# A change to a kernel

A Trainium2 kernel in Tile. Each change is traced through the code before it is run; then its result is given, and at the end why.

## The inputs

From the reference program:

~~~python
D_MODEL = 1024
BATCH = 1
SEQ = 1024
DEPTH = 1
DEC_BATCH = 8
DEC_SEQ = 4
PAST_LEN = 1024
PAGE_SIZE = 128
MIX_WIDTH = D_MODEL
ATTN_WIDTH = MIX_WIDTH // 2
CONV_WIDTH = MIX_WIDTH - ATTN_WIDTH
HEAD_DIM = 64
N_DIFF_HEADS = ATTN_WIDTH // (2 * HEAD_DIM)
CONV_KERNEL = 31
D_FF = ((8 * D_MODEL // 3 + 127) // 128) * 128
FFN_KERNEL = 3
Q_BLOCK = 128
LN_EPS = 1e-5
ALPHA = (2 * DEPTH) ** 0.25
BETA = (8 * DEPTH) ** -0.25
IN_COLS = 3 * ATTN_WIDTH + 2 * CONV_WIDTH
kernel_name = 'hymba_diffattn_conformer_convffn_deepnorm_step'
_first_inputs = setup_inputs
_narrow_inputs = setup_inputs
~~~

The reference program's inputs, by name, type and shape:

~~~text
x_prompt: float32 [1, 1024, 1024]
x_sample: float32 [8, 4, 1024]
c_prompt: float32 [1, 1024]
c_sample: float32 [8, 1024]
cache_k: float32 [1, 80, 128, 8, 64]
cache_v: float32 [1, 80, 128, 4, 128]
page_table: int32 [8, 8]
state_conv: float32 [1, 8, 30, 512]
state_ffn: float32 [1, 8, 2, 5632]
ln_emb_g: float32 [1024]
ln_emb_b: float32 [1024]
w_ada: float32 [1, 1024, 6144]
b_ada: float32 [1, 6144]
w_in: float32 [1, 1024, 2560]
lambda_q1: float32 [1, 64]
lambda_k1: float32 [1, 64]
lambda_q2: float32 [1, 64]
lambda_k2: float32 [1, 64]
subln_g: float32 [1, 128]
conv_w: float32 [1, 31, 512]
conv_b: float32 [1, 512]
conv_ln_g: float32 [1, 512]
conv_ln_b: float32 [1, 512]
w_out: float32 [1, 1024, 1024]
ln1_g: float32 [1, 1024]
ln1_b: float32 [1, 1024]
w_up: float32 [1, 1024, 5632]
ffn_conv_w: float32 [1, 3, 5632]
ffn_conv_b: float32 [1, 5632]
w_down: float32 [1, 2816, 1024]
ln2_g: float32 [1, 1024]
ln2_b: float32 [1, 1024]
~~~

## The kernel

This version passes the check below. Parts that the changes do not touch are left out, as marked.

~~~python
import math
from contextlib import ExitStack
import numpy as np
import concourse.bass as bass
import concourse.tile as tile
from concourse import mybir
from concourse.bass import ds
F32 = mybir.dt.float32
F32R = mybir.dt.float32r
I32 = mybir.dt.int32
AF = mybir.ActivationFunctionType
ALU = mybir.AluOpType
AX = mybir.AxisListType
D = 1024
KD = D // 128
SEQ = 1024
NSEQ = 8
QS = 4
NS = NSEQ * QS
T = SEQ + NS
NCH = 3
CH = T // NCH
PAST = 1024
NPG = PAST // 128
NPHYS = 80
H = 4
HD = 64
AW = 512
CW = 512
CK = 31
# ... lines 31 to 36 stand in the diff
SLOPES = [2.0 ** (-2 * (h + 1)) for h in range(H)]
MASKED = -1.0e30
PRM = {}
_n = 0
for _name, _w in (("lne_g", 8), ("lne_b", 8), ("b_ada", 48), ("conv_w", 4 * CK), ("conv_b", 4), ("cln_g", 4),
                  ("cln_b", 4), ("ln1_g", 8), ("ln1_b", 8), ("fw", 44 * 3), ("fb", 44), ("ln2_g", 8), ("ln2_b", 8),
                  ("subg", 1)):
    PRM[_name] = (_n, _w)
    _n += _w
NPRM = _n
def prompt_cols(c):
    return CH if c < NCH - 1 else CH - NS
# ... lines 49 to 54 stand in the diff
        psA = ex.enter_context(tc.tile_pool(name="psA", bufs=2, space=bass.MemoryType.PSUM))
        psB = ex.enter_context(tc.tile_pool(name="psB", bufs=4, space=bass.MemoryType.PSUM))
        def tA():
            return psA.tile([128, 2, 512], F32, tag="A", name="psa")
        def tB():
            return psB.tile([128, 1, 512], F32, tag="B", name="psb")
        cst = cpool.tile([128, 148], F32, name="cst")
        nc.sync.dma_start(cst, io["cst"])
        ident = cst[:, 0:128]
        sel = cst[:, 128:144]
        row_sl, row_nsl, row_a, row_b = (cst[:, 144 + i:145 + i] for i in range(4))
        csil = cpool.tile([128, KD, 32], F32, name="csil")
# ... lines 67 to 69 left out
        def P(name, i=0, n=1):
            o, w = PRM[name]
            return prm[:, o + i:o + i + n]
        ones_d = cpool.tile([128, 128], F32, name="ones_d")
        nc.vector.memset(ones_d, 1.0 / D)
        ones_c = cpool.tile([128, 128], F32, name="ones_c")
# ... lines 76 to 80 left out
        mod = cpool.tile([128, 48, 9], F32, name="mod")
        fst = cpool.tile([128, 44, 9, 2], F32, name="fst")
        alph = cpool.tile([128, 32], F32, name="alph")
        G1 = cpool.tile([128, 8, 9], F32, name="G1")
        B1 = cpool.tile([128, 8, 9], F32, name="B1")
        G2 = cpool.tile([128, 8, 9], F32, name="G2")
        B2 = cpool.tile([128, 8, 9], F32, name="B2")
        kdram = dpool.tile([H, 2, 128, SEQ], F32, name="kdram")
        qdram = dpool.tile([H, 2, 128, SEQ], F32, name="qdram")
# ... lines 90 to 108 stand in the diff
                nc.tensor.matmul(ps, lhsT=wh, rhs=xh, start=(i == 0), stop=False)
                nc.tensor.matmul(ps, lhsT=wh, rhs=xl, start=False, stop=False)
                nc.tensor.matmul(ps, lhsT=wl, rhs=xh, start=False, stop=(i == n - 1))
        def gemm8(w, hh, hl):
            ps = tB()
            mm3(ps[:, 0, :CH], [(w[0][:, k, :], w[1][:, k, :], hh[:, k, :], hl[:, k, :]) for k in range(KD)])
            return ps
        def rstd(pool, var, shape):
            y = pool.tile(shape, F32, tag="rs_y", name="rs_y")
            nc.scalar.activation(y, var, AF.Abs_reciprocal_sqrt, bias=eps[:, 0:1])
            t = pool.tile(shape, F32, tag="rs_t", name="rs_t")
            nc.vector.scalar_tensor_tensor(t, var, EPS, y, op0=ALU.add, op1=ALU.mult)
# ... lines 121 to 182 stand in the diff
        Vn = pvpool.tile([128, AW], F32, name="Vn")
        qb = pvpool.tile([128, H, NSEQ, 32], F32, name="qb")
        kn = pvpool.tile([128, H, 128], F32, name="kn")
        nc.gpsimd.memset(Vn, 0.0)
        nc.gpsimd.memset(qb, 0.0)
        nc.gpsimd.memset(kn, 0.0)
        pb = ExitStack()
        hpool = pb.enter_context(tc.tile_pool(name="hp", bufs=1, side="right", reuse_waits="tile"))
# ... lines 191 to 254 stand in the diff
                    o = st[:, c * CH:(c + 1) * CH]
                    if which == "q":
# ... lines 257 to 262 stand in the diff
                    hi = bpool.tile([128, SEQ], F32R, tag="qkhi", name="qkhi", bufs=1)
                    lo = bpool.tile([128, SEQ], F32R, tag="qklo", name="qklo", bufs=1)
                    nc.vector.tensor_copy(hi, st[:, :SEQ])
                    nc.gpsimd.tensor_tensor(lo, st[:, :SEQ], hi.bitcast(F32), op=ALU.subtract)
                    dst = kdram if which == "k" else qdram
                    nc.sync.dma_start(dst[h, 0], hi.bitcast(F32))
# ... lines 269 to 275 left out
                if which == "v":
                    for kt4 in range(2):
                        ps = tB()
                        for j in range(4):
                            kt = kt4 * 4 + j
                            nc.tensor.transpose(ps[:, 0, j * 128:(j + 1) * 128], st[:, kt * 128:(kt + 1) * 128], ident)
                        nc.scalar.copy(V[:, kt4 * 4:kt4 * 4 + 4, h * 128:(h + 1) * 128],
                                       ps[:, 0, :].rearrange("p (j e) -> p j e", j=4))
# ... lines 284 to 297 stand in the diff
            dtab = pc.tile([128, SEQ], F32, name="dtab", bufs=1)
            nc.sync.dma_start(dtab, io["dtab"])
            stab = pc.tile([128, PAST], F32, name="stab", bufs=1)
            nc.sync.dma_start(stab, io["stab"])
            ntab = pc.tile([128, 156], F32, name="ntab", bufs=1)
            nc.sync.dma_start(ntab, io["ntab"])
            pts = pc.tile([1, NSEQ * NPG], I32, name="pts", bufs=1)
# ... lines 305 to 308 left out
            for i in range(2):
                nc.vector.tensor_tensor(lq[:, 2 * i, :], lq[:, 2 * i, :], lq[:, 2 * i + 1, :], op=ALU.mult)
                nc.vector.tensor_reduce(ls[:, i:i + 1], lq[:, 2 * i, :], axis=AX.X, op=ALU.add)
            nc.scalar.activation(ls[:, 0:2], ls[:, 0:2], AF.Exp)
            nc.vector.tensor_tensor(ls[:, 2:3], ls[:, 0:1], ls[:, 1:2], op=ALU.subtract)
            lam2 = pc.tile([128, 2], F32, name="lam2", bufs=1)
            nc.vector.memset(lam2[:, 0:1], 1.0)
# ... lines 316 to 459 stand in the diff
                nc.scalar.activation(sq, oT[:, :, cs], AF.Square)
                for g in range(2):
                    ps = tA()
                    for i in range(2):
# ... lines 464 to 471 stand in the diff
                    nc.scalar.copy(ch[:, 4 * i:4 * i + 4, :], src[:, :, cs])
# ... lines 473 to 497 stand in the diff
            nc.sync.dma_start(stf, io["stf"])
            npl = prompt_cols(NCH - 1)
            for f0 in range(0, KF, FG):
# ... lines 501 to 507 stand in the diff
                        us = pf.tile([128, NSEQ, 2 + QS], F32, tag=f"us{i}", name=f"us{i}")
                        nc.gpsimd.memset(up[:, 0:2], 0.0)
                        nc.gpsimd.tensor_scalar(us[:, :, 0:2], stf[:, m], 1.0, None, op0=ALU.mult)
                        ups.append(up)
                        uss.append(us)
                    ah = pf.tile([128, NCH, CH], F32R, tag="ah", name="ah", bufs=3)
                    al = pf.tile([128, NCH, CH], F32R, tag="al", name="al", bufs=3)
                    for c in range(NCH):
                        npc = prompt_cols(c)
                        ts = []
                        for i, m in enumerate(ms):
                            ps = gemm8(ws[i], *h2[c])
                            up, us = ups[i], uss[i]
# ... lines 521 to 536 left out
                        g = pf.tile([128, CH], F32, tag="g", name="g")
                        nc.scalar.activation(g, ts[0], AF.Silu)
                        nc.vector.tensor_tensor(g, g, ts[1], op=ALU.mult)
                        nc.scalar.copy(ah[:, c, :], g)
                        nc.gpsimd.tensor_tensor(al[:, c, :], g, ah[:, c, :].bitcast(F32), op=ALU.subtract)
# ... lines 542 to 548 stand in the diff
                        ps = tB()
                        mm3(ps[:, 0, :CH], [(w[0][:, m, :], w[1][:, m, :], ah[:, c, :], al[:, c, :])
                                            for ah, al, w in group])
                        residual(nc, pf, accs[c][:, m, :], ps[:, 0, :], mod[:, 40 + m, :], npc)
            nc.sync.dma_start(io["ffnT"], fst)
        with tc.tile_pool(name="pg", bufs=2, reuse_waits="tile") as pg:
            yTv = io["yT"].rearrange("(k p) t -> p k t", p=128)
# ... lines 556 to 562 stand in the diff
                nc.sync.dma_start(yTv[:, :, c * CH:(c + 1) * CH], sq)
def residual(nc, pool, x, ps, gate, npc):
    nc.vector.scalar_tensor_tensor(x[:, :npc], ps[:, :npc], gate[:, 0:1], x[:, :npc], op0=ALU.mult, op1=ALU.add)
    if npc < CH:
        t = pool.tile([128, NSEQ, QS], F32, tag="rt", name="rt")
# ... lines 568 to 584 left out
    dtab = np.where(dist >= 0, -dist, MASKED).astype(np.float32)
    q = np.where(p % 32 < 8, p % 4, 0)
    stab = -(PAST + q - np.arange(PAST)[None, :]).astype(np.float32)
    ntab = np.full((128, 156), MASKED, np.float32)
# ... lines 589 to 605 left out
    a["w_in"] = wtiles(i["w_in"][0])
    a["w_out"] = wtiles(i["w_out"][0])
    a["w_up"] = wtiles(i["w_up"][0])
# ... lines 609 to 647 left out
    io = {}
    for n, v in arrays.items():
        io[n] = nc.dram_tensor(n, v.shape, mybir.dt.from_np(v.dtype), kind="ExternalInput").ap()
    for n, s in OUTS.items():
        io[n] = nc.dram_tensor(n, s, F32, kind="ExternalOutput").ap()
# ... lines 653 to 656 left out
~~~

## The check

Each version is built for the chip and then run in the instruction-level simulator with its race detector on. The run must end, and the outputs must be finite and agree with the reference within bounds. A version can fail by a data race, a semaphore race, a deadlock, NaN or inf, wrong values, a read of memory that it has not written, or a refusal by the build. The simulator fills memory that was never written with NaN and refuses most reads of bytes that still belong to an earlier tile. Tile gives a tile its slot at its first write; tiles of one tag take their slots in the order in which the code first writes them, while other ready work may be reordered; a deadlock over slots is found when the kernel is built. The race detector takes semaphore waits and drains, with what follows from them, as order. Queue order serves between TensorE's matmuls and transposes, except in the row-tile case below; on another engine it does not order a compute instruction's write after an earlier compute instruction's read, whatever the distance. It also counts as data races, when nothing orders them, two engines on one PSUM bank and 32-partition quadrant, reads included; two matmuls from different row tiles of one tiling mode into one bank and quadrant; and two Pool instructions in which different Q7 cores both read or both write the same 16 partitions, the cores being counted from each operand's start partition. A wait on an engine's compute instruction covers its earlier compute instructions. Most reads of SBUF or PSUM bytes last written under another tensor's name are refused, padding included.

## Change 1, to the kernel above

~~~diff
--- before.py
+++ after.py
@@ -31,6 +31,8 @@
 FF = 2816
 KF = FF // 128
 FG = 2
+WAHEAD = 2
+MANUAL = True
 ALPHA = 2.0 ** 0.25
 EPS = 1e-5
 LINIT = 0.8 - 0.6 * math.exp(-0.3 * 0)
@@ -49,6 +51,8 @@
 def body(tc, nc, io):
     ex = ExitStack()
     with ex:
+        if MANUAL:
+            ex.enter_context(tc.manual_schedule())
         cpool = ex.enter_context(tc.tile_pool(name="const", bufs=1))
         wpool = ex.enter_context(tc.tile_pool(name="wring", bufs=3, side="right"))
         dpool = ex.enter_context(tc.tile_pool(name="dram", bufs=1, space=bass.MemoryType.DRAM))
@@ -90,19 +94,27 @@
         xnd = dpool.tile([NCH, 128, KD, CH], F32, name="xnd")
         nc.vector.tensor_scalar(alph[:, 0:16], P("lne_g", 0, 16), ALPHA, None, op0=ALU.mult)
         nc.vector.tensor_scalar(alph[:, 16:32], P("ln1_g", 0, 16), ALPHA, None, op0=ALU.mult)
-        nw = [0]
-        def load_w(src):
-            st = wpool.tile([128, KD, 128], F32, tag="wst", name="wst")
-            nc.sync.dma_start(st, src)
-            hi = wpool.tile([128, KD, 128], F32R, tag="whi", name="whi")
-            lo = wpool.tile([128, KD, 128], F32R, tag="wlo", name="wlo")
-            nw[0] += 1
-            if nw[0] % 2:
+        wsrc = [io["w_in"][m] for t in range(4) for m in (16 + t, 12 + t)]
+        wsrc += [io["w_in"][m + h] for h in range(H) for m in (4, 0, 8)]
+        wsrc += [io["w_out"][m] for c in range(NCH) for m in range(KD)]
+        for f0 in range(0, KF, FG):
+            wsrc += [io["w_up"][m] for f in range(f0, f0 + FG) for m in (f, KF + f)]
+            wsrc += [io["w_down"][f] for f in range(f0, f0 + FG)]
+        wpos = [0, []]
+        def prefetch_w(n):
+            while wsrc and len(wpos[1]) < n:
+                st = wpool.tile([128, KD, 128], F32, tag="wst", name="wst")
+                nc.sync.dma_start(st, wsrc.pop(0))
+                hi = wpool.tile([128, KD, 128], F32R, tag="whi", name="whi")
+                lo = wpool.tile([128, KD, 128], F32R, tag="wlo", name="wlo")
                 nc.scalar.copy(hi, st)
-            else:
-                nc.vector.tensor_copy(hi, st)
-            nc.gpsimd.tensor_tensor(lo, st, hi.bitcast(F32), op=ALU.subtract)
-            return hi, lo
+                nc.gpsimd.tensor_tensor(lo, st, hi.bitcast(F32), op=ALU.subtract)
+                wpos[1].append((hi, lo))
+        def next_w(ahead=WAHEAD):
+            prefetch_w(1)
+            w = wpos[1].pop(0)
+            prefetch_w(ahead)
+            return w
         def mm3(ps, pairs):
             n = len(pairs)
             for i, (wh, wl, xh, xl) in enumerate(pairs):
@@ -121,62 +133,80 @@
             nc.vector.scalar_tensor_tensor(t, t, -0.5, y, op0=ALU.mult, op1=ALU.mult)
             nc.vector.scalar_tensor_tensor(y, t, 1.5, y, op0=ALU.add, op1=ALU.mult)
             return y
-        def bsum(pool, src, nk, ones, pre):
+        def presum(pool, src, w, to, eng=None):
+            eng = eng or nc.vector
+            w //= 2
+            s = pool.tile([128, w, CH], F32, tag="bs_s", name="bs_s", bufs=1)
+            eng.tensor_tensor(s, src[:, 0:w, :], src[:, w:2 * w, :], op=ALU.add)
+            while w > to:
+                w //= 2
+                eng.tensor_tensor(s[:, 0:w, :], s[:, 0:w, :], s[:, w:2 * w, :], op=ALU.add)
+            return s
+        def colsum(s, n, ones):
             ps = tB()
-            if pre:
-                w = nk // 2
-                s = pool.tile([128, w, CH], F32, tag="bs_s", name="bs_s")
-                nc.vector.tensor_tensor(s, src[:, 0:w, :], src[:, w:2 * w, :], op=ALU.add)
-                while w > 1:
-                    w //= 2
-                    nc.vector.tensor_tensor(s[:, 0:w, :], s[:, 0:w, :], s[:, w:2 * w, :], op=ALU.add)
-                nc.tensor.matmul(ps[:, 0, :CH], lhsT=ones, rhs=s[:, 0, :], start=True, stop=True)
-            else:
-                for k in range(nk):
-                    nc.tensor.matmul(ps[:, 0, :CH], lhsT=ones, rhs=src[:, k, :], start=(k == 0), stop=(k == nk - 1))
+            for k in range(n):
+                nc.tensor.matmul(ps[:, 0, :CH], lhsT=ones, rhs=s[:, k, :], start=(k == 0), stop=(k == n - 1))
             return ps
-        def normalize(pool, x, sq, nk, ones, pre):
-            mean = bsum(pool, x, nk, ones, pre)
-            nc.vector.tensor_tensor(x, x, mean[:, 0:1, :CH].to_broadcast([128, nk, CH]), op=ALU.subtract)
-            nc.scalar.activation(sq, x, AF.Square)
-            var = bsum(pool, sq, nk, ones, pre)
-            r = rstd(pool, var[:, 0:1, :CH], [128, 1, CH])
-            nc.vector.tensor_tensor(x, x, r.to_broadcast([128, nk, CH]), op=ALU.mult)
-        def modulate(c, xhat, hf, G, B, hh, hl):
+        def norm_steps(pool, x, sq, nk, ones, to):
+            st = {}
+            def s1():
+                st["s"] = presum(pool, x, nk, to)
+            def s2():
+                mean = colsum(st["s"], to, ones)
+                nc.vector.tensor_tensor(x, x, mean[:, 0:1, :CH].to_broadcast([128, nk, CH]), op=ALU.subtract)
+                nc.scalar.activation(sq, x, AF.Square)
+            def s3():
+                st["s"] = presum(pool, sq, nk, to)
+            def s4():
+                var = colsum(st["s"], to, ones)
+                r = rstd(pool, var[:, 0:1, :CH], [128, 1, CH])
+                nc.vector.tensor_tensor(x, x, r.to_broadcast([128, nk, CH]), op=ALU.mult)
+            return [s1, s2, s3, s4]
+        def normalize(*a):
+            for f in norm_steps(*a):
+                f()
+        def modulate(pool, c, xhat, G, B, hh, hl, ds_=range(KD), eng=None):
             npc = prompt_cols(c)
+            for d in ds_:
+                hf = pool.tile([128, CH], F32, tag="hf", name="hf", bufs=4)
+                nc.vector.tensor_scalar(hf[:, :npc], xhat[:, d, :npc], G[:, d, 0:1], B[:, d, 0:1],
+                                        op0=ALU.mult, op1=ALU.add)
+                if npc < CH:
+                    o = hf[:, npc:].rearrange("p (s q) -> p s q", q=QS)
+                    i = xhat[:, d, npc:].rearrange("p (s q) -> p s q", q=QS)
+                    nc.vector.tensor_tensor(o, i, G[:, d, 1:9].unsqueeze(2).to_broadcast([128, NSEQ, QS]), op=ALU.mult)
+                    nc.vector.tensor_tensor(o, o, B[:, d, 1:9].unsqueeze(2).to_broadcast([128, NSEQ, QS]), op=ALU.add)
+                nc.scalar.copy(hh[:, d, :], hf)
+                (eng or nc.vector).tensor_tensor(hl[:, d, :], hf, hh[:, d, :].bitcast(F32), op=ALU.subtract)
+        def affine(x, o):
             for d in range(KD):
-                nc.vector.tensor_scalar(hf[:, d, :npc], xhat[:, d, :npc], G[:, d, 0:1], B[:, d, 0:1],
+                nc.gpsimd.tensor_scalar(x[:, d, :], x[:, d, :], alph[:, o + d:o + 1 + d], alph[:, o + 8 + d:o + 9 + d],
                                         op0=ALU.mult, op1=ALU.add)
-            if npc < CH:
-                o = hf[:, :, npc:].rearrange("p d (s q) -> p d s q", q=QS)
-                i = xhat[:, :, npc:].rearrange("p d (s q) -> p d s q", q=QS)
-                nc.vector.tensor_tensor(o, i, G[:, :, 1:9].unsqueeze(3).to_broadcast([128, KD, NSEQ, QS]), op=ALU.mult)
-                nc.vector.tensor_tensor(o, o, B[:, :, 1:9].unsqueeze(3).to_broadcast([128, KD, NSEQ, QS]), op=ALU.add)
-            nc.scalar.copy(hh, hf)
-            nc.vector.tensor_tensor(hl, hf, hh.bitcast(F32), op=ALU.subtract)
-        def ada_block(pool, b):
-            wa = wpool.tile([128, KD, 128], F32, tag="wst", name="wada")
+        def ada_mm(pool, b, bufs):
+            wa = pool.tile([128, KD, 128], F32, tag="wada", name="wada", bufs=bufs)
             nc.sync.dma_start(wa, io["w_ada"][b])
             ps = tB()
             for k in range(KD):
                 g = k % 4
                 nc.tensor.matmul(ps[32 * g:32 * g + 32, 0, :128], lhsT=csil[:, k, :], rhs=wa[:, k, :],
                                  start=(k < 4), stop=(k >= 4))
-            sb = pool.tile([128, 128], F32, tag="adasb", name="adasb")
+            sb = pool.tile([128, 128], F32, tag="adasb", name="adasb", bufs=2)
             nc.scalar.copy(sb, ps[:, 0, :128])
+            return b, sb
+        def ada_out(b, sb):
             pt = tB()
             nc.tensor.transpose(pt[:, 0, :128], sb, ident)
             m = mod[:, b, :]
             nc.vector.tensor_reduce(
                 m, pt[:, 0, :128].rearrange("p (g r) -> p r g", g=4)[:, 0:9, :], axis=AX.X, op=ALU.add)
             nc.vector.tensor_scalar(m, m, P("b_ada", b), None, op0=ALU.add)
-        def mod_coef(Gt, Bt, shift, g, b):
-            sc = mod[:, shift + 8:shift + 16, :]
-            nc.vector.scalar_tensor_tensor(Gt, sc, 1.0, g.unsqueeze(2).to_broadcast([128, 8, 9]),
-                                           op0=ALU.add, op1=ALU.mult)
-            nc.vector.scalar_tensor_tensor(Bt, sc, 1.0, b.unsqueeze(2).to_broadcast([128, 8, 9]),
-                                           op0=ALU.add, op1=ALU.mult)
-            nc.vector.tensor_tensor(Bt, Bt, mod[:, shift:shift + 8, :], op=ALU.add)
+        def mod_coef(Gt, Bt, shift, g, b, d, n=1):
+            sc = mod[:, shift + 8 + d:shift + 8 + d + n, :]
+            for t, v in ((Gt, g), (Bt, b)):
+                nc.vector.scalar_tensor_tensor(t[:, d:d + n, :], sc, 1.0,
+                                               P(v, d, n).unsqueeze(2).to_broadcast([128, n, 9]),
+                                               op0=ALU.add, op1=ALU.mult)
+            nc.vector.tensor_tensor(Bt[:, d:d + n, :], Bt[:, d:d + n, :], mod[:, shift + d:shift + d + n, :], op=ALU.add)
         pv = ExitStack()
         pvpool = pv.enter_context(tc.tile_pool(name="pv", bufs=1, side="right", reuse_waits="tile"))
         V = pvpool.tile([128, 8, AW], F32, name="V")
@@ -191,64 +221,103 @@
         hh = [hpool.tile([128, KD, CH], F32R, name=f"hh{c}") for c in range(NCH)]
         hl = [hpool.tile([128, KD, CH], F32R, name=f"hl{c}") for c in range(NCH)]
         with tc.tile_pool(name="pa", bufs=2, reuse_waits="tile") as pa:
-            xs = []
             xTv = io["xT"].rearrange("(k p) t -> p k t", p=128)
+            nc.scalar.activation(csil, csil, AF.Silu)
+            xs = [pa.tile([128, KD, CH], F32, name=f"x{c}", bufs=1) for c in range(NCH)]
+            def load_x(c):
+                nc.sync.dma_start(xs[c], xTv[:, :, c * CH:(c + 1) * CH])
+            def steps(c):
+                sq = pa.tile([128, KD, CH], F32, tag="sq", name="sq", bufs=1)
+                return norm_steps(pa, xs[c], sq, KD, ones_d, 4)
+            load_x(0)
+            st = []
+            prev = None
+            for d in range(KD):
+                for w in (0, 8):
+                    cur = ada_mm(pa, w + d, 5)
+                    if prev:
+                        ada_out(*prev)
+                    prev = cur
+                if d < 3:
+                    st += steps(d)
+                if d < 2:
+                    load_x(d + 1)
+                for f in st[:2]:
+                    f()
+                del st[:2]
+                if d:
+                    mod_coef(G1, B1, 0, "lne_g", "lne_b", d - 1)
+            ada_out(*prev)
+            mod_coef(G1, B1, 0, "lne_g", "lne_b", KD - 1)
+            assert not st
+            prefetch_w(2)
             for c in range(NCH):
-                x = pa.tile([128, KD, CH], F32, tag="x", name="x", bufs=2)
-                nc.sync.dma_start(x, xTv[:, :, c * CH:(c + 1) * CH])
-                xs.append(x)
-            nc.scalar.activation(csil, csil, AF.Silu)
-            for b in range(16):
-                ada_block(pa, b)
-            mod_coef(G1, B1, 0, P("lne_g", 0, 8), P("lne_b", 0, 8))
+                modulate(pa, c, xs[c], G1, B1, hh[c], hl[c])
             for c in range(NCH):
-                x = xs[c]
-                sq = pa.tile([128, KD, CH], F32, tag="sq", name="sq", bufs=1)
-                normalize(pa, x, sq, KD, ones_d, False)
-                modulate(c, x, sq, G1, B1, hh[c], hl[c])
-                for d in range(KD):
-                    nc.gpsimd.tensor_scalar(x[:, d, :], x[:, d, :], alph[:, d:d + 1], alph[:, 8 + d:9 + d],
-                                            op0=ALU.mult, op1=ALU.add)
-                nc.sync.dma_start(xnd[c], x)
+                affine(xs[c], 0)
+                nc.sync.dma_start(xnd[c], xs[c])
         p1 = ExitStack()
         cvpool = p1.enter_context(tc.tile_pool(name="cvp", bufs=1, reuse_waits="tile"))
         cv = cvpool.tile([128, 4, T], F32, name="cv")
         bpool = pb.enter_context(tc.tile_pool(name="bp", bufs=2, reuse_waits="tile"))
+        fill = []
+        ada = [iter(range(16, 48)), None]
+        def unit(n):
+            prev, ada[1] = ada[1], None
+            b = next(ada[0], None)
+            if prev:
+                ada_out(*prev)
+            if b is not None:
+                ada[1] = ada_mm(bpool, b, 2)
+            for f in fill[:n]:
+                f()
+            del fill[:n]
+        def conv_tap(t, u, us, j):
+            acc = cv[:, t, :SEQ]
+            acs = cv[:, t, SEQ:].rearrange("p (s q) -> p s q", q=QS)
+            wj = P("conv_w", t * CK + j)
+            if j == 0:
+                nc.vector.tensor_scalar(acc, u[:, 0:SEQ], wj, P("conv_b", t), op0=ALU.mult, op1=ALU.add)
+                nc.vector.tensor_scalar(acs, us[:, :, 0:QS], wj, P("conv_b", t), op0=ALU.mult, op1=ALU.add)
+            else:
+                nc.vector.scalar_tensor_tensor(acc, u[:, j:j + SEQ], wj, acc, op0=ALU.mult, op1=ALU.add)
+                nc.vector.scalar_tensor_tensor(acs, us[:, :, j:j + QS], wj, acs, op0=ALU.mult, op1=ALU.add)
         for t in range(4):
-            wg = load_w(io["w_in"][16 + t])
+            w = next_w()
             sig = bpool.tile([128, NCH, CH], F32, tag="sig", name="sig", bufs=1)
             for c in range(NCH):
-                ps = gemm8(wg, hh[c], hl[c])
+                ps = gemm8(w, hh[c], hl[c])
                 nc.scalar.activation(sig[:, c, :], ps[:, 0, :CH], AF.Sigmoid)
-            wa = load_w(io["w_in"][12 + t])
-            u = bpool.tile([128, CK - 1 + SEQ], F32, tag="u", name="u")
-            us = bpool.tile([128, NSEQ, CK - 1 + QS], F32, tag="us", name="us")
+                unit(2)
+            w = next_w()
+            u = bpool.tile([128, CK - 1 + SEQ], F32, tag="u", name="u", bufs=3)
+            us = bpool.tile([128, NSEQ, CK - 1 + QS], F32, tag="us", name="us", bufs=3)
             nc.gpsimd.memset(u[:, :CK - 1], 0.0)
             nc.sync.dma_start(us[:, :, :CK - 1], io["stc"][t])
             for c in range(NCH):
-                ps = gemm8(wa, hh[c], hl[c])
+                ps = gemm8(w, hh[c], hl[c])
                 npc = prompt_cols(c)
                 o = CK - 1 + c * CH
                 nc.vector.tensor_tensor(u[:, o:o + npc], ps[:, 0, :npc], sig[:, c, :npc], op=ALU.mult)
                 if npc < CH:
                     nc.vector.tensor_tensor(us[:, :, CK - 1:], ps[:, 0, npc:CH].rearrange("p (s q) -> p s q", q=QS),
                                             sig[:, c, npc:].rearrange("p (s q) -> p s q", q=QS), op=ALU.mult)
+                unit(2)
             nc.sync.dma_start(io["convT"][t][:, 0, :], u[:, SEQ:])
             nc.sync.dma_start(io["convT"][t][:, 1:9, :], us[:, :, QS:])
-            acc = cv[:, t, :SEQ]
-            acs = cv[:, t, SEQ:].rearrange("p (s q) -> p s q", q=QS)
-            for j in range(CK):
-                wj = P("conv_w", t * CK + j)
-                if j == 0:
-                    nc.vector.tensor_scalar(acc, u[:, 0:SEQ], wj, P("conv_b", t), op0=ALU.mult, op1=ALU.add)
-                    nc.vector.tensor_scalar(acs, us[:, :, 0:QS], wj, P("conv_b", t), op0=ALU.mult, op1=ALU.add)
-                else:
-                    nc.vector.scalar_tensor_tensor(acc, u[:, j:j + SEQ], wj, acc, op0=ALU.mult, op1=ALU.add)
-                    nc.vector.scalar_tensor_tensor(acs, us[:, :, j:j + QS], wj, acs, op0=ALU.mult, op1=ALU.add)
+            fill += [lambda a=(t, u, us, j): conv_tap(*a) for j in range(CK)]
+        def conv_norm(c):
+            x = cv[:, :, c * CH:(c + 1) * CH]
+            sq = bpool.tile([128, 4, CH], F32, tag="cvsq", name="cvsq", bufs=1)
+            def act():
+                for t in range(4):
+                    nc.scalar.activation(x[:, t, :], x[:, t, :], AF.Silu, bias=P("cln_b", t), scale=P("cln_g", t))
+            return norm_steps(bpool, x, sq, 4, ones_c, 1) + [act]
+        for c in range(NCH):
+            fill += conv_norm(c)
         for h in range(H):
             for which in ("k", "q", "v"):
-                m = {"q": 0, "k": 4, "v": 8}[which] + h
-                w = load_w(io["w_in"][m])
+                w = next_w()
                 st = bpool.tile([128, T], F32, tag="st", name="st")
                 for c in range(NCH):
                     ps = gemm8(w, hh[c], hl[c])
@@ -257,6 +326,7 @@
                         nc.scalar.mul(o, ps[:, 0, :CH], 1.0 / (8.0 * SLOPES[h]))
                     else:
                         nc.scalar.copy(o, ps[:, 0, :CH])
+                    unit(3)
                 if which in ("k", "v"):
                     nc.sync.dma_start(io[which + "T"][h], st)
                 if which in ("k", "q"):
@@ -284,14 +354,10 @@
                     ps = tB()
                     nc.tensor.transpose(ps[:NS, 0, :128], st[:, SEQ:], ident)
                     nc.scalar.copy(Vn[:NS, h * 128:(h + 1) * 128], ps[:NS, 0, :128])
+        while fill or ada[1]:
+            unit(1)
+        mod_coef(G2, B2, 24, "ln1_g", "ln1_b", 0, 8)
         pb.close()
-        with tc.tile_pool(name="pl", bufs=2, reuse_waits="tile") as pl:
-            for c in range(NCH):
-                x = cv[:, :, c * CH:(c + 1) * CH]
-                sq = pl.tile([128, 4, CH], F32, tag="cvsq", name="cvsq", bufs=1)
-                normalize(pl, x, sq, 4, ones_c, True)
-                for t in range(4):
-                    nc.scalar.activation(x[:, t, :], x[:, t, :], AF.Silu, bias=P("cln_b", t), scale=P("cln_g", t))
         opool = p1.enter_context(tc.tile_pool(name="op", bufs=1, reuse_waits="tile"))
         oT = opool.tile([128, H, T], F32, name="oT")
         with tc.tile_pool(name="pc", bufs=2, reuse_waits="tile") as pc:
@@ -316,144 +382,204 @@
             nc.vector.tensor_scalar(lam2[:, 1:2], ls[:, 2:3], LINIT, -1.0, op0=ALU.add, op1=ALU.mult)
             crow = pc.tile([128, 1], F32, name="crow", bufs=1)
             nc.vector.scalar_tensor_tensor(crow, lam2[:, 1:2], row_b, row_a, op0=ALU.mult, op1=ALU.add)
-            stacks = {}
-            def load_stack(h):
+            kst, qst = {}, {}
+            def load_k(h):
                 ks = pc.tile([128, 2, SEQ], F32R, tag="ks", name="ks")
                 for i in range(2):
-                    r = slice(64 * i, 64 * i + 64)
-                    nc.gpsimd.dma_start(ks[r], kdram[h, i].rearrange("(m d) t -> d m t", m=2))
-                stacks[h] = [ks]
+                    nc.gpsimd.dma_start(ks[64 * i:64 * i + 64], kdram[h, i].rearrange("(m d) t -> d m t", m=2))
+                kst[h] = ks
             def load_q(h, half):
                 qs = pc.tile([128, 2, 2, 512], F32R, tag="qs", name="qs")
                 for i in range(2):
-                    r = slice(64 * i, 64 * i + 64)
                     for l in range(2):
-                        nc.gpsimd.dma_start(qs[r, l], qdram[h, l][:, half * 512:half * 512 + 512]
+                        nc.gpsimd.dma_start(qs[64 * i:64 * i + 64, l],
+                                            qdram[h, l][:, half * 512:half * 512 + 512]
                                             .rearrange("(m d) t -> d m t", m=2))
-                stacks[h].append(qs)
-            def prompt_unit(h, qt):
-                ks, qs = stacks[h][0], stacks[h][1 + qt // 4]
-                qo = (qt % 4) * 128
-                n = (qt + 1) * 128
-                nch, w = (1, n) if n <= 512 else (2, n // 2)
-                mx = pc.tile([128, 2], F32, tag="mx", name="mx")
-                sm = pc.tile([128, 2], F32, tag="sm", name="sm")
-                pt = []
-                for m in range(2):
+                qst[h, half] = qs
+            class Prompt:
+                def __init__(self, h, qt):
+                    self.h, self.qt, self.n = h, qt, (qt + 1) * 128
+                    self.nch, self.w = (1, self.n) if self.n <= 512 else (2, self.n // 2)
+                    self.mx = pc.tile([128, 2], F32, tag="mx", name="mx", bufs=3)
+                    self.sm = pc.tile([128, 2], F32, tag="sm", name="sm", bufs=3)
+                    self.p = []
+                def scores(self, m):
+                    ks, qs = kst[self.h], qst[self.h, self.qt // 4]
+                    qo = (self.qt % 4) * 128
+                    n, nch, w = self.n, self.nch, self.w
                     ps = tA()
                     for i in range(nch):
                         for l in range(2):
                             nc.tensor.matmul(ps[:, i, :w], lhsT=qs[:, l, m, qo:qo + 128],
                                              rhs=ks[:, m, i * w:(i + 1) * w], start=(l == 0), stop=(l == 1))
-                    p = pc.tile([128, SEQ], F32, tag="p", name="p", bufs=4)
-                    o = SEQ - n
+                    p = pc.tile([128, SEQ], F32, tag="p", name="p", bufs=6)
                     nc.vector.tensor_tensor_reduce(
                         out=p[:, :n].rearrange("p (i w) -> p i w", i=nch), in0=ps[:, :nch, :w],
-                        in1=dtab[:, o:].rearrange("p (i w) -> p i w", i=nch), scale=1.0, scalar=-3.0e38,
-                        op0=ALU.add, op1=ALU.max, accum_out=mx[:, m:m + 1])
-                    pt.append(p)
-                nc.vector.tensor_scalar(mx, mx, -SLOPES[h], None, op0=ALU.mult)
-                for m in range(2):
-                    nc.scalar.activation(pt[m][:, :n], pt[m][:, :n], AF.Exp, bias=mx[:, m:m + 1], scale=SLOPES[h],
-                                         accum_out=sm[:, m:m + 1])
-                nc.vector.reciprocal(sm, sm)
-                nc.vector.tensor_tensor(sm, sm, lam2, op=ALU.mult)
-                a = pt[0]
-                nc.scalar.activation(a[:, :n], a[:, :n], AF.Copy, scale=sm[:, 0:1])
-                nc.vector.scalar_tensor_tensor(a[:, :n], pt[1][:, :n], sm[:, 1:2], a[:, :n],
-                                               op0=ALU.mult, op1=ALU.add)
-                po = tB()
-                for k0 in range(0, qt + 1, 4):
-                    k1 = min(k0 + 4, qt + 1)
+                        in1=dtab[:, SEQ - n:].rearrange("p (i w) -> p i w", i=nch), scale=1.0, scalar=-3.0e38,
+                        op0=ALU.add, op1=ALU.max, accum_out=self.mx[:, m:m + 1])
+                    self.p.append(p)
+                    if m == 1:
+                        nc.vector.tensor_scalar(self.mx, self.mx, -SLOPES[self.h], None, op0=ALU.mult)
+                def exps(self):
+                    for m in range(2):
+                        p = self.p[m][:, :self.n]
+                        nc.scalar.activation(p, p, AF.Exp, bias=self.mx[:, m:m + 1], scale=SLOPES[self.h],
+                                             accum_out=self.sm[:, m:m + 1])
+                def combine(self):
+                    sm, n = self.sm, self.n
+                    nc.vector.reciprocal(sm, sm)
+                    nc.vector.tensor_tensor(sm, sm, lam2, op=ALU.mult)
+                    a = self.p[0][:, :n]
+                    nc.scalar.activation(a, a, AF.Copy, scale=sm[:, 0:1])
+                    nc.vector.scalar_tensor_tensor(a, self.p[1][:, :n], sm[:, 1:2], a, op0=ALU.mult, op1=ALU.add)
+                def flip(self):
+                    self.at = []
+                    for k0 in range(0, self.qt + 1, 4):
+                        k1 = min(k0 + 4, self.qt + 1)
+                        ps = tB()
+                        for kt in range(k0, k1):
+                            nc.tensor.transpose(ps[:, 0, (kt - k0) * 128:(kt - k0 + 1) * 128],
+                                                self.p[0][:, kt * 128:(kt + 1) * 128], ident)
+                        at = pc.tile([128, 512], F32, tag="at", name="at", bufs=3)
+                        nc.scalar.copy(at[:, :(k1 - k0) * 128], ps[:, 0, :(k1 - k0) * 128])
+                        self.at.append((at, k0, k1))
+                def values(self):
+                    po = tB()
+                    h, qt = self.h, self.qt
+                    for at, k0, k1 in self.at:
+                        for kt in range(k0, k1):
+                            nc.tensor.matmul(po[:, 0, :128], lhsT=V[:, kt, h * 128:(h + 1) * 128],
+                                             rhs=at[:, (kt - k0) * 128:(kt - k0 + 1) * 128],
+                                             start=(kt == 0), stop=(kt == qt))
+                    nc.scalar.copy(oT[:, h, qt * 128:(qt + 1) * 128], po[:, 0, :128])
+            class Sample:
+                def __init__(self, s):
+                    self.s, self.k, self.v = s, [], []
+                def load(self, src, tag, to):
+                    for half in range(2):
+                        t = pc.tile([128, 4, AW], F32, tag=tag, name=tag)
+                        for g in range(4):
+                            i = self.s * NPG + half * 4 + g
+                            pg = nc.sync.value_load(pts[0:1, i:i + 1], min_val=0, max_val=NPHYS - 1)
+                            nc.sync.dma_start(t[:, g, :], io[src][ds(pg, 1)].rearrange("o p c -> (o p) c"))
+                        to.append(t)
+                def load_k(self):
+                    self.load("kc", "kt", self.k)
+                def load_v(self):
+                    self.load("vc", "vt", self.v)
+                def scores(self, part):
+                    if part == 0:
+                        self.p = pc.tile([128, PAST + 128], F32, tag="sp", name="sp", bufs=1)
+                        self.mx = pc.tile([128, 3], F32, tag="smx", name="smx")
+                        self.sm = pc.tile([128, 1], F32, tag="ssm", name="ssm")
                     ps = tB()
-                    for kt in range(k0, k1):
-                        nc.tensor.transpose(ps[:, 0, (kt - k0) * 128:(kt - k0 + 1) * 128],
-                                            a[:, kt * 128:(kt + 1) * 128], ident)
-                    at = pc.tile([128, 512], F32, tag="at", name="at", bufs=3)
-                    nc.scalar.copy(at[:, :(k1 - k0) * 128], ps[:, 0, :(k1 - k0) * 128])
-                    for kt in range(k0, k1):
-                        nc.tensor.matmul(po[:, 0, :128], lhsT=V[:, kt, h * 128:(h + 1) * 128],
-                                         rhs=at[:, (kt - k0) * 128:(kt - k0 + 1) * 128],
-                                         start=(kt == 0), stop=(kt == qt))
-                nc.scalar.copy(oT[:, h, qt * 128:(qt + 1) * 128], po[:, 0, :128])
-            def sample_unit(s):
-                kts, vts = [], []
-                for half in range(2):
-                    kt = pc.tile([128, 4, AW], F32, tag="kt", name="kt")
-                    vt = pc.tile([128, 4, AW], F32, tag="vt", name="vt")
-                    for g in range(4):
-                        i = s * NPG + half * 4 + g
-                        pg = nc.sync.value_load(pts[0:1, i:i + 1], min_val=0, max_val=NPHYS - 1)
-                        nc.sync.dma_start(kt[:, g, :], io["kc"][ds(pg, 1)].rearrange("o p c -> (o p) c"))
-                        nc.sync.dma_start(vt[:, g, :], io["vc"][ds(pg, 1)].rearrange("o p c -> (o p) c"))
-                    kts.append(kt)
-                    vts.append(vt)
-                ps = tA()
-                for half in range(2):
+                    n = 512 if part < 2 else 128
                     for h in range(H):
-                        nc.tensor.matmul(ps[32 * h:32 * h + 32, half, :].rearrange("p (g k) -> p g k", g=4),
-                                         lhsT=qb[:, h, s, :], rhs=kts[half][:, :, h * 128:(h + 1) * 128],
-                                         start=True, stop=True)
-                pn = tB()
-                for h in range(H):
-                    nc.tensor.matmul(pn[32 * h:32 * h + 32, 0, :128], lhsT=qb[:, h, s, :], rhs=kn[:, h, :],
-                                     start=True, stop=True)
-                p = pc.tile([128, PAST + 128], F32, tag="sp", name="sp", bufs=1)
-                mx = pc.tile([128, 2], F32, tag="smx", name="smx")
-                nc.vector.tensor_tensor_reduce(
-                    out=p[:, :PAST].rearrange("p (i w) -> p i w", i=2), in0=ps,
-                    in1=stab.rearrange("p (i w) -> p i w", i=2), scale=1.0, scalar=-3.0e38,
-                    op0=ALU.add, op1=ALU.max, accum_out=mx[:, 0:1])
-                nc.vector.tensor_tensor_reduce(
-                    out=p[:, PAST:], in0=pn[:, 0, :128], in1=ntab[:, 28 - 4 * s:156 - 4 * s], scale=1.0, scalar=mx[:, 0:1],
-                    op0=ALU.add, op1=ALU.max, accum_out=mx[:, 1:2])
-                nc.vector.tensor_scalar(mx[:, 1:2], mx[:, 1:2], row_nsl, None, op0=ALU.mult)
-                sm = pc.tile([128, 1], F32, tag="ssm", name="ssm")
-                nc.scalar.activation(p, p, AF.Exp, bias=mx[:, 1:2], scale=row_sl, accum_out=sm)
-                nc.vector.reciprocal(sm, sm)
-                nc.vector.tensor_tensor(sm, sm, crow, op=ALU.mult)
-                pT = pc.tile([128, 9, 128], F32, tag="spT", name="spT", bufs=1)
-                for k0, k1 in ((0, 4), (4, 8), (8, 9)):
-                    pp = tB()
-                    for kt in range(k0, k1):
-                        nc.tensor.transpose(pp[:, 0, (kt - k0) * 128:(kt - k0 + 1) * 128],
-                                            p[:, kt * 128:(kt + 1) * 128], ident)
-                    nc.scalar.copy(pT[:, k0:k1, :], pp[:, 0, :(k1 - k0) * 128].rearrange("p (j r) -> p j r", r=128))
-                po = tB()
-                for kt in range(9):
-                    for h in range(H):
-                        hs = slice(h * 128, (h + 1) * 128)
-                        rhs = vts[kt // 4][:, kt % 4, hs] if kt < 8 else Vn[:, hs]
-                        nc.tensor.matmul(po[32 * h:32 * h + 32, 0, :128], lhsT=pT[:, kt, 32 * h:32 * h + 32], rhs=rhs,
-                                         start=(kt == 0), stop=(kt == 8))
-                om = pc.tile([128, 128], F32, tag="om", name="om")
-                nc.scalar.activation(om, po[:, 0, :128], AF.Copy, scale=sm[:, 0:1])
-                pf = tB()
-                nc.tensor.matmul(pf[:, 0, :16], lhsT=om, rhs=sel, start=True, stop=True)
-                nc.scalar.copy(oT[:, :, SEQ + s * QS:SEQ + (s + 1) * QS],
-                               pf[:, 0, :16].rearrange("p (h q) -> p h q", h=H))
-            load_stack(0)
+                        o = ps[32 * h:32 * h + 32, 0, :n]
+                        if part < 2:
+                            rhs = self.k[part][:, :, h * 128:(h + 1) * 128]
+                            o = o.rearrange("p (g k) -> p g k", g=4)
+                        else:
+                            rhs = kn[:, h, :]
+                        nc.tensor.matmul(o, lhsT=qb[:, h, self.s, :], rhs=rhs, start=True, stop=True)
+                    tab = (stab[:, part * 512:(part + 1) * 512] if part < 2
+                           else ntab[:, 28 - QS * self.s:156 - QS * self.s])
+                    nc.vector.tensor_tensor_reduce(
+                        out=self.p[:, part * 512:part * 512 + n], in0=ps[:, 0, :n], in1=tab, scale=1.0,
+                        scalar=self.mx[:, part - 1:part] if part else -3.0e38, op0=ALU.add, op1=ALU.max,
+                        accum_out=self.mx[:, part:part + 1])
+                def exps(self):
+                    mx, sm, p = self.mx[:, 2:3], self.sm, self.p
+                    nc.vector.tensor_scalar(mx, mx, row_nsl, None, op0=ALU.mult)
+                    nc.scalar.activation(p, p, AF.Exp, bias=mx, scale=row_sl, accum_out=sm)
+                    nc.vector.reciprocal(sm, sm)
+                    nc.vector.tensor_tensor(sm, sm, crow, op=ALU.mult)
+                def flip(self):
+                    self.pT = pc.tile([128, 9, 128], F32, tag="spT", name="spT", bufs=1)
+                    for k0, k1 in ((0, 4), (4, 8), (8, 9)):
+                        pp = tB()
+                        for kt in range(k0, k1):
+                            nc.tensor.transpose(pp[:, 0, (kt - k0) * 128:(kt - k0 + 1) * 128],
+                                                self.p[:, kt * 128:(kt + 1) * 128], ident)
+                        nc.scalar.copy(self.pT[:, k0:k1, :],
+                                       pp[:, 0, :(k1 - k0) * 128].rearrange("p (j r) -> p j r", r=128))
+                def values(self):
+                    po = tB()
+                    for kt in range(9):
+                        for h in range(H):
+                            hs = slice(h * 128, (h + 1) * 128)
+                            rhs = self.v[kt // 4][:, kt % 4, hs] if kt < 8 else Vn[:, hs]
+                            nc.tensor.matmul(po[32 * h:32 * h + 32, 0, :128], lhsT=self.pT[:, kt, 32 * h:32 * h + 32],
+                                             rhs=rhs, start=(kt == 0), stop=(kt == 8))
+                    self.om = pc.tile([128, 128], F32, tag="om", name="om")
+                    nc.scalar.activation(self.om, po[:, 0, :128], AF.Copy, scale=self.sm[:, 0:1])
+                def out(self):
+                    pf = tB()
+                    nc.tensor.matmul(pf[:, 0, :16], lhsT=self.om, rhs=sel, start=True, stop=True)
+                    o = SEQ + self.s * QS
+                    nc.scalar.copy(oT[:, :, o:o + QS], pf[:, 0, :16].rearrange("p (h q) -> p h q", h=H))
+            units = [(h, qt) for h in range(H) for qt in range(8)]
+            NU = len(units)
+            smp = [Sample(s) for s in range(NSEQ)]
+            load_k(0)
             load_q(0, 0)
+            smp[0].load_k()
             load_q(0, 1)
-            ab = 16
-            for h in range(H):
+            smp[0].load_v()
+            pr = {}
+            def start(i):
+                if i < NU:
+                    pr[i] = Prompt(*units[i])
+                    pr[i].scores(0)
+            for i in range(2):
+                start(i)
+                pr[i].scores(1)
+            pr[0].exps()
+            pr[0].combine()
+            for i, (h, qt) in enumerate(units):
+                s, ph = divmod(i, 4)
                 if h + 1 < H:
-                    load_stack(h + 1)
-                for qt in range(8):
-                    if h + 1 < H and qt in (4, 7):
-                        load_q(h + 1, qt // 7)
-                    prompt_unit(h, qt)
-                    if qt % 4 == 1:
-                        sample_unit(h * 2 + qt // 4)
-                    if ab < 48:
-                        ada_block(pc, ab)
-                        ab += 1
-            mod_coef(G2, B2, 24, P("ln1_g", 0, 8), P("ln1_b", 0, 8))
+                    if qt == 0:
+                        load_k(h + 1)
+                    if qt == 2:
+                        load_q(h + 1, 0)
+                    if qt == 6:
+                        load_q(h + 1, 1)
+                pr[i].flip()
+                start(i + 2)
+                if i + 1 < NU:
+                    pr[i + 1].exps()
+                if ph == 0:
+                    if s:
+                        smp[s - 1].out()
+                        smp[s].load_v()
+                    smp[s].scores(0)
+                elif ph == 1:
+                    smp[s].scores(2)
+                    smp[s].exps()
+                    if s + 1 < NSEQ:
+                        smp[s + 1].load_k()
+                elif ph == 2:
+                    smp[s].flip()
+                else:
+                    smp[s].values()
+                pr[i].values()
+                if i + 2 < NU:
+                    pr[i + 2].scores(1)
+                if i + 1 < NU:
+                    pr[i + 1].combine()
+                if ph == 0:
+                    smp[s].scores(1)
+                del pr[i]
+            smp[-1].out()
+            prefetch_w(2)
         pv.close()
         rpool = ex.enter_context(tc.tile_pool(name="rp", bufs=1, side="right", reuse_waits="tile"))
         accs = [rpool.tile([128, KD, CH], F32, name=f"acc{c}") for c in range(NCH)]
         with tc.tile_pool(name="pe", bufs=2, reuse_waits="tile") as pe:
             cats = {}
+            subg = pe.tile([128, 1], F32, name="subg", bufs=1)
+            nc.vector.tensor_scalar(subg, P("subg"), 1.0 - LINIT, None, op0=ALU.mult)
             def cat_prep(c):
                 cs = slice(c * CH, (c + 1) * CH)
                 sq = pe.tile([128, H, CH], F32, tag="osq", name="osq", bufs=1)
@@ -464,8 +590,7 @@
                         nc.tensor.matmul(ps[:, i, :CH], lhsT=ones_e, rhs=sq[:, 2 * g + i, :], start=True, stop=True)
                     r = rstd(pe, ps[:, :, :CH], [128, 2, CH])
                     o = oT[:, 2 * g:2 * g + 2, cs]
-                    nc.vector.tensor_tensor(o, o, r, op=ALU.mult)
-                nc.vector.tensor_scalar(oT[:, :, cs], oT[:, :, cs], P("subg"), 1.0 - LINIT, op0=ALU.mult, op1=ALU.mult)
+                    nc.vector.scalar_tensor_tensor(o, o, subg, r, op0=ALU.mult, op1=ALU.mult)
                 ch = rpool.tile([128, KD, CH], F32R, tag="cath", name="cath", bufs=3)
                 cl = rpool.tile([128, KD, CH], F32R, tag="catl", name="catl", bufs=3)
                 for i, src in enumerate((oT, cv)):
@@ -473,25 +598,33 @@
                     nc.vector.tensor_tensor(cl[:, 4 * i:4 * i + 4, :], src[:, :, cs],
                                             ch[:, 4 * i:4 * i + 4, :].bitcast(F32), op=ALU.subtract)
                 cats[c] = (ch, cl)
-            h2 = []
-            for c in range(NCH):
-                cat_prep(c)
+            def project(c):
                 x = accs[c]
                 nc.sync.dma_start(x, xnd[c])
                 npc = prompt_cols(c)
                 for m in range(KD):
-                    w = load_w(io["w_out"][m])
+                    w = next_w()
                     ps = gemm8(w, *cats[c])
                     residual(nc, pe, x[:, m, :], ps[:, 0, :], mod[:, 16 + m, :], npc)
+            h2 = []
+            def norm1(c):
+                x = accs[c]
                 sq = pe.tile([128, KD, CH], F32, tag="sq", name="sq", bufs=1)
-                normalize(pe, x, sq, KD, ones_d, True)
+                normalize(pe, x, sq, KD, ones_d, 1)
                 a = rpool.tile([128, KD, CH], F32R, tag="cath", name="h2h", bufs=3)
                 b = rpool.tile([128, KD, CH], F32R, tag="catl", name="h2l", bufs=3)
-                modulate(c, x, sq, G2, B2, a, b)
-                for d in range(KD):
-                    nc.gpsimd.tensor_scalar(x[:, d, :], x[:, d, :], alph[:, 16 + d:17 + d], alph[:, 24 + d:25 + d],
-                                            op0=ALU.mult, op1=ALU.add)
+                modulate(pe, c, x, G2, B2, a, b)
+                affine(x, 16)
                 h2.append((a, b))
+            cat_prep(0)
+            cat_prep(1)
+            project(0)
+            cat_prep(2)
+            project(1)
+            norm1(0)
+            project(2)
+            norm1(1)
+            norm1(2)
         p1.close()
         with tc.tile_pool(name="pf", bufs=2, reuse_waits="tile") as pf:
             stf = pf.tile([128, 44, NSEQ, 2], F32, name="stf", bufs=1)
@@ -501,7 +634,7 @@
                 group = []
                 for f in range(f0, min(f0 + FG, KF)):
                     ms = (f, KF + f)
-                    ws = [load_w(io["w_up"][m]) for m in ms]
+                    ws = [next_w(), next_w()]
                     ups, uss = [], []
                     for i, m in enumerate(ms):
                         up = pf.tile([128, 2 + SEQ], F32, tag=f"up{i}", name=f"up{i}")
@@ -542,7 +675,8 @@
                     for i, m in enumerate(ms):
                         nc.gpsimd.tensor_scalar(fst[:, m, 0, :], ups[i][:, SEQ:], 1.0, None, op0=ALU.mult)
                         nc.gpsimd.tensor_scalar(fst[:, m, 1:9, :], uss[i][:, :, QS:], 1.0, None, op0=ALU.mult)
-                    group.append((ah, al, load_w(io["w_down"][f])))
+                    group.append((ah, al))
+                group = [g + (next_w(1), ) for g in group]
                 for c in range(NCH):
                     npc = prompt_cols(c)
                     for m in range(KD):
@@ -556,7 +690,7 @@
             for c in range(NCH):
                 x = accs[c]
                 sq = pg.tile([128, KD, CH], F32, tag="sq", name="sq")
-                normalize(pg, x, sq, KD, ones_d, False)
+                normalize(pg, x, sq, KD, ones_d, 4)
                 for d in range(KD):
                     nc.vector.tensor_scalar(sq[:, d, :], x[:, d, :], P("ln2_g", d), P("ln2_b", d),
                                             op0=ALU.mult, op1=ALU.add)
~~~

### Trace

1. The hunks in order.
 - Constants: `WAHEAD`, `MANUAL`; `tc.manual_schedule()` is entered around the whole body.
 - Weights: a list `wsrc` and `prefetch_w`/`next_w` replace `load_w`; tags `wst`, `whi`, `wlo`, 3 slots each.
 - Norms: `presum`/`colsum`/`norm_steps`, tag `bs_s` with 1 slot; `modulate` per `d` through `hf` (4 slots); `affine` on Pool; `ada_mm`/`ada_out` with tags `wada` and `adasb`; `mod_coef` by ranges.
 - Phase a: x tiles with one slot each, interleaved ada blocks and norm steps.
 - Phase b: the conv taps become a list `fill`, drained by `unit(n)`; `u` and `us` get 3 slots; conv norm joins the list.
 - Attention: classes `Prompt` and `Sample`, a staged loop; tags `p` (6), `mx`/`sm` (3), `at` (3), `ks`, `qs`, `kt`, `vt`.
 - Output projection: `subg` scaled once; `project`/`norm1` reordered over `cath`/`catl` (3).
 - FFN: two `next_w()`, then `next_w(1)` for the down weights; the final norm uses `to`=4.

2. Weight order. `wsrc` gives 16+t, 12+t for t 0..3; then per head 4+h, 0+h, 8+h, which matches `("k", "q", "v")`; then w_out 8 per chunk; then per pair of f the four up and two down blocks. The consumers pop in that order, so the right weight reaches each gemm.

3. Weight slots in phase b. `next_w` pops one and leaves two prefetched, so three are live in three slots. The third takes the slot of the weight consumed before, whose gemms are already written. No trouble there.

4. Phase a steps. d=0 adds four steps for chunk 0 and runs two; d=1 runs step 3 and 4 after adding chunk 1; d=2 adds chunk 2; d=5 empties the list, since 12 steps at two a trip take six trips. `sq` has one slot, and s1 of chunk 1 runs after s4 of chunk 0. `bs_s` is read by `colsum` before the next `presum`. `mod_coef(…, d - 1)` at trip d needs mod blocks d-1 and 8+d-1. Block 8+d-1 is the `prev` at the start of trip d and is emitted by `ada_out` after `ada_mm(d)`. Written before read.

5. Conv taps: how many are issued before each new `u`? Question: with 3 slots of `u`, are all 31 taps of t=0 issued before the fourth `u` is first written?
 - `fill += [lambda a=(t, u, us, j): conv_tap(*a) for j in range(CK)]` stands at the end of trip t, so during t=0 every `unit(2)` finds `fill` empty.
 - After t=0: 31 taps queued, j=0..30, all reading u0.
 - t=1: three units in the sigmoid loop and three in the value loop, 6 × 2 = 12 taps. u1 takes slot 1. Its taps go behind those of u0.
 - t=2: 12 more, total 24, j=0..23. u2 takes slot 2.
 - t=3: the sigmoid loop issues 3 × 2 = 6, total 30, j=0..29 of t=0.
 - Then `u = bpool.tile(... bufs=3)` and `nc.gpsimd.memset(u[:, :CK - 1], 0.0)`: the fourth `u`, which must take slot 0. Tap j=30 of t=0 has not been written yet; it reads `u[:, 30:30 + SEQ]` of u0.
 The count is one short: 30 of 31.

6. Does something resolve this? The release of u0 depends on every accessor, tap 30 included. Under `manual_schedule` the printed order is taken as the order of each engine; the body of that call is not printed. In that order:
 - Pool: the memset of u3 waits for u0's release, which waits for tap 30 on VectorE.
 - VectorE: next in the code, in the c=0 trip, comes `nc.vector.tensor_tensor(u[:, o:o + npc], ps[:, 0, :npc], sig[:, c, :npc], op=ALU.mult)`, a write of u3 itself. It needs the same slot.
 - Only after it comes `unit(2)`, whose first tap is j=30 of t=0, on VectorE.
 So a VectorE write waits for a later VectorE instruction. ScalarE and VectorE queues are strict FIFO by the Trainium skill's PSUM page, so VectorE cannot step over the write to reach the tap. `us` has the same count: 3 slots, its DMA from `io["stc"][t]` waits for `conv_tap` j=30, which also reads `us`. This is a cycle, independent of timing.
 Were the order free to change, tap 30 could be taken ahead of the write of u3; the manual schedule removes that freedom.

7. Attention slots, for completeness. `p`: unit i holds two, i+1 two, i+2 gets its first after `pr[i].flip()`, so six suffice. `qs`: `load_q(h + 1, 0)` at qt=2 takes the slot whose last reader, unit (h,3), had both `scores` written at qt=1; half 1 at qt=6 follows (h,7) at qt=5. `kt` is reloaded in phase 1 after `scores(1)` at the end of phase 0; `vt` at phase 0 after `values` of phase 3. `sp` is refilled after `flip`. These fit.

8. `cath`: cat 0, cat 1, then `project(0)`, cat 2, `project(1)`; `norm1(0)` takes slot 0 after `project(0)` has read it, and `norm1(1)` and `norm1(2)` likewise follow their projections. Fits.

9. FFN weights. At entry two up blocks are prefetched. First `next_w()` pops up0 and adds up2: live up0, up1, up2. Second pops up1 and adds up3: four live in three slots, while up0's gemms are written only below. `nc.scalar.copy(hi, st)` for up3 wants the `whi` slot of up0 before any gemm on up0 appears. In the written order the slot is again asked for before the release. Whether the build would pass depends on who evacuates `ps` in lines 521-536, which are left out: gemm of up0 for c=2 needs a fifth `tB` slot out of four. As an allocation in code order it is a second cycle of the same kind.

10. Weighing. Step 6 is met first and holds on every schedule that keeps the written order: the fourth `u` wants the slot of u0 with one of 31 taps still to come behind it on the same VectorE queue. Step 9 is a second, later case. No wrong operand, race or uninitialised read was found ahead of them. The forecast is a deadlock over slots, expected to be found when the kernel is built; the doubt that remains is what `manual_schedule` permits.

Verdict before the run: it deadlocks (chance of passing: 5 in 100).

### Result

The version deadlocked.

~~~text
DeadlockException: Deadlock detected!
Tile us_1686 (needed by I-1688, InstDMACopy from kernel.py::296) is waiting for a slot of tag 'us' (without tag= or offset=, a tile's tag is its name) of pool 'bp' (bufs=3); all of that tag's slots are held by us_1082, us_1384, us_792.
Tile u_1685 (needed by I-1687, InstMemset from kernel.py::295) is waiting for a slot of tag 'u' (without tag= or offset=, a tile's tag is its name) of pool 'bp' (bufs=3); all of that tag's slots are held by u_1081, u_1383, u_791.
If the tiles on a line above must be live at the same time, raise bufs= for their tag or give some of them another tag.
  line 787, in kernel: with tile.TileContext(nc) as tc:
~~~

## Trying a fix

Step 5 found it: u_1685 and us_1686 are the fourth pair, and u_791 and us_792, held by tap 30, are the first. `unit(3)` after each sigmoid gives 15 + 15 + 9 = 39 taps. Step 9's same slip is mended with `next_w(1)` twice.

~~~diff
--- before.py
+++ after.py
@@ -289,5 +289,5 @@
                 ps = gemm8(w, hh[c], hl[c])
                 nc.scalar.activation(sig[:, c, :], ps[:, 0, :CH], AF.Sigmoid)
-                unit(2)
+                unit(3)
             w = next_w()
             u = bpool.tile([128, CK - 1 + SEQ], F32, tag="u", name="u", bufs=3)
@@ -635,5 +635,5 @@
                 for f in range(f0, min(f0 + FG, KF)):
                     ms = (f, KF + f)
-                    ws = [next_w(), next_w()]
+                    ws = [next_w(1), next_w(1)]
                     ups, uss = [], []
                     for i, m in enumerate(ms):
~~~

The 31 taps of the first `u` now precede the fourth. In the FFN the two current weights plus one ahead fill three slots, and each further load follows the gemms of the weight it displaces; the down pair plus one ahead also fits. No tile grows, so the space total is unchanged. Left-out lines and later races never reached by the failed build remain the risk, but the recounted rings all close in written order. Chance of passing: 80 in 100.

The patched version passed the check.

The run confirms that the two edits together pass the check; the patched version was not run on a chip. It cures the slot fault of step 5. The FFN hunk was not tested alone, so it is not proven to be needed. It gives up part of the change's load-ahead there: while a group's up weights are used, one weight is held ahead and not two. A fourth slot each for `u` and `us` would also take away this wait, if the space allows it.

## Why change 1 failed

The deciding rule is Tile's: a tile takes its slot at its first write, and the slot is free only after the last use of the tile that held it. In written order that last use, tap j=30 on VectorE, stands behind VectorE's own first write of the new `u`, and that write needs the slot that the tap holds, so neither can go first.

The kernel before the change ran all 31 taps inside the trip, before the next `u` was first written.

On a chip. The build stops while the instructions are being ordered, so no program exists and nothing reaches a chip.

The trace in hindsight. The forecast was right. Step 5 decided it with its count of taps, and step 6 followed it to the VectorE write that stands ahead of tap j=30; the message names the two tags. The cycle shown by the printed lines goes through `u`: `us` has the same count, but VectorE writes the new `us` only in the last trip of `c`, after the `unit(2)` that issues tap j=30.

Step 6 leaves the effect of `manual_schedule` open, since its body is not printed; the result agrees with its reading. Step 9 rests partly on left-out lines. Its count holds: up0 to up3 would be live in three slots. It goes too far in calling this a second cycle of the same kind, and so does the fix's "same slip": here a ScalarE copy waits for later TensorE gemms, which is a cycle only if those gemms in turn wait for something behind the copy, and that depends on lines 521-536. The message does not report it, so no run shows it by itself. The patched version does not have it: `next_w(1), next_w(1)` leaves up0, up1 and up2 live in the first FFN trip.

To carry over. When a loop's work is queued and drained a few items per later trip, count the items issued before a tile's slot is first needed again; if the order is kept as written and the old tile's last use stands behind a write of the new tile on the same engine, or otherwise has to wait for one, either drain the queue sooner or give the tag more slots.
